# A change to a kernel

A Trainium2 kernel in raw Bass. Each change is traced through the code before it is run; then its result is given, and at the end why.

## The inputs

From the reference program:

~~~python
D_MODEL = 1024
BATCH = 1
SEQ = 256
DEPTH = 1
RWKV_HEADS = 8
RWKV_HD = 64
RWKV_W = RWKV_HEADS * RWKV_HD
DECAY_LORA = 64
ICLR_LORA = 64
VRES_LORA = 32
GATE_LORA = 128
LNX_EPS = 64e-5
SB_HEADS = 8
SB_HD = 64
SB_W = SB_HEADS * SB_HD
SB_BLOCK = 128
MEM_LEN = 256
MEM_HEADS = 4
MEM_HD = 128
MEM_W = MEM_HEADS * MEM_HD
N_BRANCH = 3
BRANCH_W = 512
D_FF = 2816
CONV_W = 3
NORM_EPS = 1e-6
RWKV_SPLITS = (RWKV_W, RWKV_W, RWKV_W, DECAY_LORA, ICLR_LORA, GATE_LORA)
RWKV_COLS = sum(RWKV_SPLITS)
IN_COLS = RWKV_COLS + 3 * SB_W + MEM_W + N_BRANCH * D_MODEL
D_MIX = D_MODEL
ATTN_HEADS = 8
ATTN_HD = 64
ATTN_W = ATTN_HEADS * ATTN_HD
MOBA_BLOCK = 256
MOBA_TOPK = 3
Q_BLOCK = 128
REC_HEADS = 4
REC_DK = 128
REC_DV = 128
REC_W = REC_HEADS * REC_DK
REC_VW = REC_HEADS * REC_DV
REC_CHUNK = 64
PEER_HEADS = 8
PEER_NKEYS = 128
PEER_N = PEER_NKEYS * PEER_NKEYS
PEER_DKEY = 256
PEER_TOPK = 16
PEER_TOKEN_BLOCK = 128
IN_COLS_2 = sum(IN_WIDTHS)
_drawn_inputs = setup_inputs
def setup_inputs(seed=0):
    out = dict(first_inputs(seed))
    for name, value in second_inputs(seed + 1).items():
        if name != "x":
            out[name + "_2"] = value
    return out
def setup_inputs(seed=0):
    import zlib
    import numpy as np
    out = dict(_drawn_inputs(seed))
    spreads = {}
    factors = {'decay_w2': 6.478,
     'iclr_a0': 4.214,
     'k_k': 29.915,
     'k_a': 2.948,
     'lnx_g': 13.854,
     'lnx_b': 30.951,
     'sb_q_norm_g': 18.298,
     'sb_k_norm_g': 15.928,
     'mem_norm_g': 8.0,
     'mem_q_norm_g': 8.0,
     'mem_k_norm_g': 8.0,
     'conv_b': 11.8,
     'rec_lb_logits_2': 3.026,
     'rec_norm_g_2': 46.088,
     'norm2_g_2': 47.09,
     'norm2_g': 4.732,
     'norm1_g_2': 2.788}
    for name, (base, spread) in spreads.items():
        noise = np.random.default_rng([zlib.crc32(name.encode()), seed]).standard_normal(out[name].shape)
        drawn = base * np.exp(spread * noise) if base else spread * noise
        out[name] = __import__('jax').numpy.asarray(drawn.astype(out[name].dtype))
    for name, factor in factors.items():
        out[name] = (out[name] * factor).astype(out[name].dtype)
    return out
~~~

## The kernel

This version passes the check below. Parts that the changes do not touch are left out, as marked.

~~~python
import numpy as np
import concourse.bass as bass
from concourse import mybir
F32 = mybir.dt.float32
U32 = mybir.dt.uint32
F32R = mybir.dt.float32r
ALU = mybir.AluOpType
ACT = mybir.ActivationFunctionType
AX = mybir.AxisListType
P = 128
T = 256
D = 1024
KT = D // P
RH, RHD = 8, 64
SH, SHD = 8, 64
MH, MHD = 4, 128
MEM = 256
FF = 2816
FT = FF // P
BH, BHD = 8, 64
GH = 4
NK, TOPK, PH = 128, 16, 8
SLOTS = 4
PAGE = 8 * P
BIG = 3.0e38
DECAY_SCALE = -float(np.exp(-0.5))
N_IN_A, N_SBV, N_MK, N_MV, N_GATE = 26, 4, 4, 4, 24
N_BR, N_OUT, N_UP, N_DOWN = 12, 8, 2 * FT, FT
N_IN2, N_TOK2, N_OUT2, N_WQ = 20, 8, 8, 16
STAGES = ["in_a", "sbv", "mk", "mv", "gate", "branch", "out", "up", "down", "in2", "tok2", "out2", "wq"]
COUNTS = [N_IN_A, N_SBV, N_MK, N_MV, N_GATE, N_BR, N_OUT, N_UP, N_DOWN, N_IN2, N_TOK2, N_OUT2, N_WQ]
PAGE0 = {s: sum(COUNTS[:i]) for i, s in enumerate(STAGES)}
N_PAGES = sum(COUNTS)
SPLIT0 = PAGE0["branch"]
TILED = [s for s in STAGES if s not in ("branch", "down")]
TILE0 = {s: sum(COUNTS[STAGES.index(x)] for x in TILED[:i]) for i, s in enumerate(TILED)}
VECS = [("mu", 14), ("norm1_g", 8), ("decay_w0", 4), ("iclr_a0", 4), ("k_k", 4), ("k_a", 4), ("r_k", 4),
# ... lines 38 to 40 left out
VCOL = {n: sum(c for _, c in VECS[:i]) for i, (n, _) in enumerate(VECS)}
N_VEC = sum(c for _, c in VECS)
LEVELS = [1, 2, 4, 8, 16, 32, 64]
C_IDENT, C_ONES, C_BLK64, C_INCL, C_STRICT, C_SUFFIX, C_LEVEL = [P * i for i in range(7)]
C_ALIBI = C_LEVEL + P * len(LEVELS)
C_IOTA = C_ALIBI + 2 * T
N_CONST = C_IOTA + TOPK
SQ = {n: i + 1 for i, n in enumerate(["kk", "bonus", "sbq", "sbk", "mq", "mk", "gn_var", "hn"])}
SUM = {n: i + 1 for i, n in enumerate(["kk", "bonus", "sbq", "sbk", "mq", "mk", "gn_mean", "gn_var", "hn"])}
ROOT = {n: i + 1 for i, n in enumerate(["kk", "sbq", "sbk", "mq", "mk", "gn_var", "hn"])}
HEAD0 = {"mem": 0, "moba": MH}
def constants():
    c = np.zeros((P, N_CONST), np.float32)
    p, f = np.arange(P)[:, None], np.arange(P)[None, :]
    c[:, C_IDENT:C_IDENT + P] = p == f
    c[:, C_ONES:C_ONES + P] = 1
    c[:, C_BLK64:C_BLK64 + P] = p // 64 == f // 64
    c[:, C_INCL:C_INCL + P] = f >= p
    c[:, C_STRICT:C_STRICT + P] = f > p
    c[:, C_SUFFIX:C_SUFFIX + P] = p >= f
    for i, h in enumerate(LEVELS):
        c[:, C_LEVEL + P * i:C_LEVEL + P * (i + 1)] = (p // (2 * h) == f // (2 * h)) & (p % (2 * h) < h) & (f % (2 * h) >= h)
    s = np.arange(T)[None, :]
    for tt in range(2):
        t = p + P * tt
        c[:, C_ALIBI + T * tt:C_ALIBI + T * (tt + 1)] = np.where(s <= t, s - t, -1e30)
    c[:, C_IOTA:C_IOTA + TOPK] = np.arange(TOPK)
    return c
def build(nc, A):
    sems = {}
    def S(name):
        if name not in sems:
            sems[name] = nc.semaphore(name).__enter__()
        return sems[name]
    def sb(name, shape, dt=F32):
        return nc.sbuf_tensor(name, shape, dt).__enter__()[tuple(slice(None) for _ in shape)]
# ... lines 77 to 81 left out
    ARENA = 41200
    bank = [nc.psum_tensor(f"bank{i}", [P, 512], F32).__enter__() for i in range(8)]
    def room(name, size):
        space = nc.sbuf_tensor(name, [P, size], F32)
        whole = space.__enter__()
        def at(off, *shape):
            n = int(np.prod(shape))
            assert off + n <= size, (name, off, n)
            v = whole[:, off:off + n]
            if len(shape) == 2:
                v = v.rearrange("p (a b) -> p a b", b=shape[1])
            if len(shape) == 3:
                v = v.rearrange("p (a b c) -> p a b c", b=shape[1], c=shape[2])
            if len(shape) == 4:
                v = v.rearrange("p (a b c d) -> p a b c d", b=shape[1], c=shape[2], d=shape[3])
            return v
        return space, at
    space1, at = room("arena_mix", ARENA)
    def two(ap, b):
        return ap.rearrange("p (a b) -> p a b", b=b)
    def cst(c, n=P):
        return const[:, c:c + n]
    ident, ones, blk64 = cst(C_IDENT), cst(C_ONES), cst(C_BLK64)
    def many(ap, n):
        return ap.unsqueeze(1).broadcast_to([ap.shape[0], n, ap.shape[1]])
    def each(ap, n):
        return ap.unsqueeze(2).broadcast_to([ap.shape[0], ap.shape[1], n])
    def V(name, i=0):
        return vec[:, VCOL[name] + i:VCOL[name] + i + 1]
# ... lines 111 to 123 left out
    AR = at(W0 + 11264, 4, 2, 2, P)
# ... lines 125 to 130 left out
    Y = at(W0 + 16664, 4, T)
    free = [W0 + 512 * i for i in range(14)] + [W0 + 17688, W0 + 18200] + [2048 + 512 * i for i in range(6)] \
        + [512 * i for i in range(4)] + [11776 + 8 * T + 512 * i for i in range(6)]
    MT, DD, DT, PP, CT, RB, KA, RK = ([at(free[4 * b + g], 4, P) for g in range(4)] for b in range(8))
# ... lines 135 to 151 left out
    YS_AT = W0 + 13400
    ys_space = [nc.sbuf_tensor("under_ys", [P, YS_AT - 2 * SLOTS * PAGE - 2 * KT * T], F32)] \
        + [nc.sbuf_tensor(n, [P, 12, T], F32R) for n in ("ys_hi", "ys_lo")]
# ... lines 155 to 157 left out
    ff_space = [nc.sbuf_tensor(n, [P, FT, T], F32R) for n in ("ff_hi", "ff_lo")]
# ... lines 159 to 183 left out
    ATT = {"mem": 0, "moba": 1}
# ... lines 185 to 189 left out
    htok = at3(10496, 2, D)
# ... lines 191 to 199 left out
    UVS = 8
    e_act, e_gelu = at3(13812, UVS), at3(13820, UVS)
    gate_p = at3(13828, 2, P)
    eidx = at3(14084, 2, P).bitcast(U32)
    uv = [at3(14340 + 2 * D * i, 2 * D) for i in range(UVS - 3)] + [at3(2 * D * i, 2 * D) for i in range(3)]
    yt = at3(24580, 2, D)
    junk = at3(26628, D)
    diag = at3(27652, UVS, P)
    def done(eng, ins, sem, n):
        ins.then_inc(S(sem), 1)
        eng.wait_ge(S(sem), n)
    def chain(eng, name):
        n = [0]
        def step(ins):
            n[0] += 1
            done(eng, ins, name, n[0])
        return step
    def barrier(eng, k):
        eng.drain().then_inc(S("phase_done"), 1)
        eng.wait_ge(S("phase_done"), 3 * k)
    block = nc.Block().__enter__()
    @block.sync
    def _(sp):
        sp.dma_start(const[:, :], A["const"]).then_inc(S("const_in"), 16)
        sp.dma_start(vec[:, :], A["vec"]).then_inc(S("vec_in"), 16)
        sp.dma_start(x[:, :, :], A["xT"]).then_inc(S("x_in"), 16)
        def load(slot, page, n):
            sp.dma_start(ring[:, slot, :], page).then_inc(S(f"page_in{slot}"), 16)
        def reload(sem, first, at, n, i=None):
            page = first + n
            sp.wait_ge(S(sem), at + n + 1 if i is None else i * SLOTS + at + n + 1)
            src = A["pages"][page] if i is None else A["pages"][bass.ds(i * SLOTS + page, 1)].rearrange("o p c -> (o p) c")
            load(page % SLOTS, src, 1)
        for s in range(SLOTS):
            load(s, A["pages"][s], 1)
        for sem, first, end, at in (("page_done", SLOTS, SPLIT0 + SLOTS, 0), ("lo_ready", SPLIT0 + SLOTS, N_PAGES, 0)):
# ... lines 236 to 245 left out
    def _(pe):
        mm = nc.tensor.matmul
        def page_ready(page, i=None):
            if page >= SPLIT0:
                n = page - SPLIT0 + 1
                pe.wait_ge(S("lo_ready"), n if i is None else i * SLOTS + n)
                return
            n = page // SLOTS + 1
            pe.wait_ge(S(f"page_in{page % SLOTS}"), 16 * n if i is None else i * 16 + 16 * n)
        def products(page, hi, lo):
            slot = page % SLOTS
            if page < SPLIT0:
                return [(ring[:, slot, :], hi)]
            return [(w_hi[:, slot, :], hi), (w_hi[:, slot, :], lo), (w_lo[:, slot, :], hi)]
        def linear(stage, src, by_token=False, part=None):
            first, n = part or (0, COUNTS[STAGES.index(stage)])
            page0, tile0 = PAGE0[stage] + first, TILE0[stage] + first
            def one(b, i=None):
                page, tile = page0 + b, tile0 + b
                page_ready(page, i)
                pe.wait_ge(S("tile_taken"), tile + 1 if i is None else i * SLOTS + tile + 1)
                out, ways = bank[page % SLOTS], products(page, src, x_lo)
                for tt in range(2 if by_token else 1):
                    for k in range(KT):
                        for n_, (w, y) in enumerate(ways):
                            w, y = w[:, k * P:(k + 1) * P], y[:, k, :]
                            flags = dict(start=k == 0 and n_ == 0, stop=k == KT - 1 and n_ == len(ways) - 1)
                            if by_token:
                                last = mm(out[:, tt * P:(tt + 1) * P], y[:, tt * P:(tt + 1) * P], w, **flags)
                            else:
                                last = mm(out[:, 0:T], w, y, **flags)
                last.then_inc(S("page_done"), 1)
            groups = n // SLOTS
            if groups > 1:
                with pe.Fori(0, groups) as i:
                    for b in range(SLOTS):
                        one(b, i)
            else:
                for b in range(groups * SLOTS):
                    one(b)
            for b in range(groups * SLOTS, n):
                one(b)
        def wide(page0, n, hi, lo=None):
            for k in range(n):
                page_ready(page0 + k)
                ways = products(page0 + k, hi, lo)
                for j in range(KT):
                    for n_, (w, y) in enumerate(ways):
                        last = mm(bank[j][:, 0:T], w[:, j * P:(j + 1) * P], y[:, k, :], start=k == 0 and n_ == 0,
                                  stop=k == n - 1 and n_ == len(ways) - 1)
                last.then_inc(S("page_done"), 1)
        def norm_sum(i):
            pe.wait_ge(S("norm_sq"), i + 1)
            for k in range(KT):
                last = mm(bank[4][:, 0:T], ones, norm_at[i][0][:, k, :], start=k == 0, stop=k == KT - 1)
            last.then_inc(S("norm_sum"), 1)
        def head_sum(name, mat, src, b0, wait=True):
            if wait:
                pe.wait_ge(S("head_sq"), SQ[name])
            for j in range(2):
                last = mm(bank[b0 + j][:, :], mat, src[:, 2 * j:2 * j + 2, :], start=True, stop=True)
            last.then_inc(S("head_sum"), 1)
# ... lines 308 to 341 left out
        for tt in range(2):
            for ft in range(4):
                last = nc.tensor.transpose(bank[4 + tt][:, ft * P:(ft + 1) * P], raw_v[:, ft, tt * P:(tt + 1) * P], ident)
        last.then_inc(S("vtok"), 1)
        pe.wait_ge(S("scaled"), 1)
        for ft in range(4):
            nc.tensor.transpose(bank[6][:, ft * P:(ft + 1) * P], bT[:, ft, 0:P], ident)
            last = nc.tensor.transpose(bank[7][:, ft * P:(ft + 1) * P], kT[:, ft, 0:P], ident)
        last.then_inc(S("bktok"), 1)
        barrier(pe, 1)
# ... lines 352 to 361 left out
        for G in range(4):
            pe.wait_ge(S("inv_start"), G + 1)
            pe.wait_ge(S("pairs_read"), 4 + G + 1)
            for hh in range(4):
                last = nc.tensor.transpose(bank[2 * G][:, hh * P:(hh + 1) * P], DT[G][:, hh, :], ident)
            last.then_inc(S("inv_flip"), 1)
        for lv in range(6):
            for G in range(4):
                if lv == 0:
                    pe.wait_ge(S("inv_flip_copied"), G + 1)
                else:
                    pe.wait_ge(S("inv"), 4 * (lv - 1) + G + 1)
                pe.wait_ge(S("cross"), 4 * lv + G + 1)
# ... lines 375 to 386 left out
        for c in range(2):
            for h in range(8):
# ... lines 389 to 391 left out
                if c:
                    last = mm(out, AR[o:o + 64, ft, 1, 0, :], S1[o:o + 64, ft, :], start=False, stop=True)
            last.then_inc(S("g_up"), 1)
            pe.wait_ge(S("g_copied"), c + 1)
# ... lines 396 to 399 left out
            for h in range(8):
                g, hh, ft, o = 2 * c + h // 4, h % 4, h // 2, (h % 2) * 64
                out = bank[2][o:o + 64, ft * P:(ft + 1) * P]
                mm(out, Us[:, h * 64:h * 64 + 64], RB[g][:, hh, :], start=True, stop=False)
                last = mm(out, Vtok[:, c, h * 64:h * 64 + 64], RK[g][:, hh, :], start=False, stop=c == 0)
                if c:
                    last = mm(out, S1[o:o + 64, ft, :], AR[o:o + 64, ft, 1, 1, :], start=False, stop=True)
            last.then_inc(S("y_up"), 1)
            if c == 0:
                for h in range(8):
                    ft, o = h // 2, (h % 2) * 64
                    out = bank[3][o:o + 64, ft * 64:(ft + 1) * 64]
                    mm(out, Btok[:, h * 64:h * 64 + 64], Us[:, h * 64:h * 64 + 64], start=True, stop=False)
                    last = mm(out, Ktok[:, h * 64:h * 64 + 64], Vtok[:, 0, h * 64:h * 64 + 64], start=False, stop=True)
                last.then_inc(S("state_up"), 1)
                pe.wait_ge(S("state_done"), 1)
                pe.wait_ge(S("y_copied"), 1)
        pe.wait_ge(S("y_copied"), 2)
        head_sum("gn_mean", blk64, Y, 4, wait=False)
        head_sum("gn_var", blk64, Vtok_sq, 6)
        barrier(pe, 2)
# ... lines 421 to 429 left out
        for h in range(SH):
# ... lines 431 to 434 left out
            mm(bank[b][:, 0:P], cst(C_SUFFIX), sbb[:, h, 0:P], start=True, stop=True)
            mm(bank[b][:, P:T], cst(C_SUFFIX), sbb[:, h, P:T], start=True, stop=False)
            mm(bank[b][:, P:T], ones, sbb[:, h, T:zc], start=False, stop=True)
            mm(bank[b][:, T:zc], cst(C_SUFFIX), sbb[:, h, T:zc], start=True, stop=True).then_inc(S("sbc_up"), 1)
        linear("gate", hn, part=(16, 4))
        pe.wait_ge(S("sb_attn"), 1)
        for h in range(SH):
# ... lines 442 to 444 left out
            mm(out[:, 0:P], v0, sba[:, h, 0:P], start=True, stop=True)
            mm(out[:, P:T], v0, sba[:, h, P:T], start=True, stop=False)
            mm(out[:, P:T], v1, sba[:, h, T:zc], start=False, stop=True).then_inc(S("sbo_up"), 1)
        pe.wait_ge(S("sbo_taken"), 1)
        def att_score(name, n, hd, q, k, h):
            ft, o = h // (P // hd), (h % (P // hd)) * hd
            for tt in range(2):
                last = mm(bank[4 + h % 2][:, tt * T:(tt + 1) * T], q[o:o + hd, ft, tt * P:(tt + 1) * P], k[o:o + hd, ft, :],
                          start=True, stop=True)
            last.then_inc(S("att_s"), 1)
        def att_out(name, n, hd, q, k, v, h):
            ft, o = h // (P // hd), (h % (P // hd)) * hd
            pe.wait_ge(S("att_p"), HEAD0[name] + h + 1)
            for tt in range(2):
                for mt in range(2):
                    last = nc.tensor.transpose(bank[6][:, mt * T + tt * P:mt * T + (tt + 1) * P],
                                               att_p[ATT[name]][h % 2][:, tt, mt * P:(mt + 1) * P], ident)
            last.then_inc(S("att_t"), 1)
            if h + 2 < n:
# ... lines 464 to 494 left out
        for page in range(PAGE0["tok2"], PAGE0["tok2"] + N_TOK2, 2):
            page_ready(page + 1)
            pe.wait_ge(S("tile_taken"), TILE0["tok2"] + page - PAGE0["tok2"] + 2)
            slot = page % SLOTS
            ways = [(x_hi, w_hi), (x_lo, w_hi), (x_hi, w_lo)]
            for tt in range(2):
                for k in range(KT):
                    for n_, (y, w) in enumerate(ways):
                        last = mm(bank[slot + tt][:, 0:2 * P], y[:, k, tt * P:(tt + 1) * P], w[:, slot:slot + 2, k * P:(k + 1) * P],
                                  start=k == 0 and n_ == 0, stop=k == KT - 1 and n_ == len(ways) - 1)
            last.then_inc(S("page_done"), 2)
# ... lines 506 to 509 left out
        for lv in range(9):
            pe.wait_ge(S("h_sides"), lv + 1)
            if lv:
                pe.wait_ge(S("h_added"), lv)
            ql, kl = (hq, hk) if lv == 0 else (hQ, hK)
            for tt in range(2 if lv < 8 else 1):
                for h in range(GH):
                    s0, t0 = (tt * P, tt * P) if lv < 8 else (0, P)
                    last = mm(bank[tt][:, h * P:(h + 1) * P], kl[:, h, s0:s0 + P], ql[:, h, t0:t0 + P], start=True, stop=True)
            last.then_inc(S("h_pairs"), 1)
            if lv < BH:
                att_out(*moba, lambda ft, mt, o: tok2[:, ft, mt, o:o + 64], lv)
        pe.wait_ge(S("h_added"), 9)
        for h in range(GH):
            out = bank[2 + h // 2]
            c0 = (h % 2) * T
            mm(out[:, c0:c0 + P], tok2[:, 4 + h, 0, :], hacc[:, 0, h, :], start=True, stop=True)
            mm(out[:, c0 + P:c0 + T], tok2[:, 4 + h, 1, :], hacc[:, 1, h, :], start=True, stop=False)
            last = mm(out[:, c0 + P:c0 + T], tok2[:, 4 + h, 0, :], hx[:, h, :], start=False, stop=True)
        last.then_inc(S("h_out"), 1)
        head_sum("hn", ones, hE, 0)
        barrier(pe, 8)
        linear("out2", x_hi)
        barrier(pe, 9)
        norm_sum(4)
        pe.wait_ge(S("norm_out"), 5)
        for tt in range(2):
            for k in range(KT):
                last = nc.tensor.transpose(bank[4 + 2 * tt + k // 4][:, (k % 4) * P:(k % 4 + 1) * P], hn[:, k, tt * P:(tt + 1) * P],
                                           ident)
        last.then_inc(S("htok_up"), 1)
        pe.wait_ge(S("subk_in"), 16)
        for c in range(4):
            linear("wq", x_hi, part=(4 * c, 4))
            pe.wait_ge(S("tile_taken"), SLOTS + TILE0["wq"] + 4 * c + 4)
            if c == 0:
                pe.wait_ge(S("htok_in"), 1)
            if c >= 2:
                pe.wait_ge(S("score_taken"), 2 * c - 2)
            for tt in range(2):
                for i in range(4):
                    hc = 4 * c + i
                    last = mm(bank[4 + (2 * c + tt) % 4][:, i * NK:(i + 1) * NK], qp[:, hc, tt * P:(tt + 1) * P], subk[:, hc, :],
                              start=True, stop=True)
                last.then_inc(S("score_up"), 1)
        for tt in range(2):
            y = bank[2 * tt:2 * tt + 2]
            def add(slot, i, start, stop):
                pe.wait_ge(S("diag_ready"), i)
                for j in range(2):
                    last = mm(y[j][:, :], diag[:, slot, :], uv[slot][:, D + j * 512:D + (j + 1) * 512], start=start, stop=stop)
                last.then_inc(S("row_used"), 1)
            for s in range(UVS):
                add(s, tt * P + s + 1, s == 0, False)
            with pe.Fori(1, P // UVS - 1) as i:
                for s in range(UVS):
                    add(s, i * UVS + tt * P + s + 1, False, False)
            for s in range(UVS):
                add(s, tt * P + P - UVS + s + 1, False, s == UVS - 1)
        pe.wait_ge(S("y_tok"), 1)
        for tt in range(2):
            for k in range(KT):
                last = nc.tensor.transpose(bank[4 + k // 2][:, (k % 2) * T + tt * P:(k % 2) * T + (tt + 1) * P],
                                           yt[:, tt, k * P:(k + 1) * P], ident)
        last.then_inc(S("y_feat"), 1)
        norm_sum(5)
    @block.scalar
    def _(act):
        step = chain(act, "act_step")
        A_ = nc.scalar.activation
        act.dma_start(at(W0 + 4096, KT, T), A["memT"]).then_inc(S("mem_in"), 16)
        act.dma_start(lora_w[0:64, 0, :], A["decay_w2"]).then_inc(S("lora_w_in"), 16)
        act.dma_start(lora_w[64:128, 0, :], A["iclr_a2"]).then_inc(S("lora_w_in"), 16)
        act.dma_start(lora_w[:, 1, :], A["gate_g2"]).then_inc(S("lora_w_in"), 16)
        def norm_root(i):
            act.wait_ge(S("norm_mean"), i + 1)
            A_(norm_at[i][1], norm_at[i][1], ACT.Sqrt).then_inc(S("norm_root"), 1)
        def head_root(name, dst):
            act.wait_ge(S("head_mean"), ROOT[name])
            A_(dst, dst, ACT.Sqrt).then_inc(S("head_root"), 1)
        def high(page, i=None):
            n = 16 * (page // SLOTS + 1)
            act.wait_ge(S(f"page_in{page % SLOTS}"), n if i is None else i * 16 + n)
            act.wait_ge(S("page_done"), page - 3 if i is None else i * SLOTS + page - 3)
            A_(w_hi[:, page % SLOTS, :], ring[:, page % SLOTS, :], ACT.Copy).then_inc(S("hi_ready"), 1)
        def high_ahead(page, i=None):
            if page >= SPLIT0 and page + 3 < N_PAGES:
                high(page + 3, i)
        def take(stage, dst, func=ACT.Copy, part=None):
            first, n = part or (0, COUNTS[STAGES.index(stage)])
            page0 = PAGE0[stage] + first
            dst = dst[:, first:first + n, :]
            def one(b, i=None):
                page = page0 + b
                high_ahead(page, i)
                act.wait_ge(S("page_done"), page + 1 if i is None else i * SLOTS + page + 1)
                out = dst[:, b, :] if i is None else dst[:, bass.ds(i * SLOTS + b, 1), :]
                src = bank[page % SLOTS][:, 0:T]
                A_(out, src if i is None else src.unsqueeze(1), func).then_inc(S("tile_taken"), 1)
            groups = n // SLOTS
            if page0 + n == N_PAGES:
                groups -= 1
            if groups > 1:
                with act.Fori(0, groups) as i:
                    for b in range(SLOTS):
                        one(b, i)
            else:
                for b in range(groups * SLOTS):
                    one(b)
            for b in range(groups * SLOTS, n):
                one(b)
        def flat(v):
            return v.rearrange("p a b c -> p a (b c)")
# ... lines 623 to 659 left out
        for tt in range(2):
# ... lines 661 to 700 left out
        def att_exp(name, h):
            act.wait_ge(S("att_z"), HEAD0[name] + h + 1)
            for tt in range(2):
                last = A_(att_p[ATT[name]][h % 2][:, tt, :], att_z[ATT[name]][h % 2][:, tt, :], ACT.Exp, bias=att_m[ATT[name]][h % 2][:, tt:tt + 1],
                          accum_out=att_s[ATT[name]][h % 2][:, tt:tt + 1])
            last.then_inc(S("att_e"), 1)
        def att_take(name, hd, dst, h):
            ft, o = h // (P // hd), (h % (P // hd)) * hd
            act.wait_ge(S("att_t"), HEAD0[name] + h + 1)
            A_(att_t[ATT[name]][h % 2], two(bank[6][:, :], T), ACT.Copy).then_inc(S("att_tc"), 1)
            act.wait_ge(S("att_o"), HEAD0[name] + h + 1)
            A_(dst[o:o + hd, ft, :], bank[7][o:o + hd, 0:T], ACT.Copy).then_inc(S("att_oc"), 1)
# ... lines 713 to 725 left out
        page0 = PAGE0["up"]
        with act.Fori(0, N_UP // 4) as i:
            for b in range(4):
                high_ahead(page0 + b, i)
                if b == 0:
                    act.wait_ge(S("glu_done"), i * 2 + 2)
                act.wait_ge(S("page_done"), i * 4 + page0 + b + 1)
                cw = vec[:, bass.ds(i * 4 + VCOL["conv_w2"] + b, 1)]
                cb = vec[:, bass.ds(i * 4 + VCOL["conv_b"] + b, 1)]
                A_(conv_u[:, b, :], bank[(page0 + b) % SLOTS][:, 0:T], ACT.Identity, bias=cb, scale=cw)\
                    .then_inc(S("conv_centre"), 1)
# ... lines 737 to 776 left out
        for tt in range(2):
            for j in range(2):
                last = A_(htok[:, tt, j * 512:(j + 1) * 512], bank[4 + 2 * tt + j][:, :], ACT.Copy)
        last.then_inc(S("htok_in"), 1)
        for c in range(4):
# ... lines 782 to 786 left out
        def soft_exp(j):
            act.wait_ge(S("soft_in"), j + 1)
            A_(soft[:, j, :], soft[:, j, :], ACT.Exp, accum_out=rsum[:, j:j + 1]).then_inc(S("soft_exp"), 1)
        soft_exp(0)
        soft_exp(1)
        for j in range(2 * PH):
            with act.Fori(0, TOPK // UVS) as i:
                for s in range(UVS):
                    act.wait_ge(S("dot_ready"), i * UVS + j * TOPK + s + 1)
                    A_(e_gelu[:, s:s + 1], e_act[:, s:s + 1], ACT.Gelu).then_inc(S("gelu_ready"), 1)
            if j + 2 < 2 * PH:
                soft_exp(j + 2)
        act.wait_ge(S("row_used"), 2 * P)
        for tt in range(2):
            for j in range(2):
# ... lines 802 to 805 left out
    def _(dve):
        step = chain(dve, "dve_step")
        v = nc.vector
        tt_ = v.tensor_tensor
        stt = v.scalar_tensor_tensor
        ts = v.tensor_scalar
        def norm(i, src, gain, dst, out_sem="norm_out"):
            nsq, nroot, ninv = norm_at[i]
            tt_(nsq, src, src, ALU.mult).then_inc(S("norm_sq"), 1)
            dve.wait_ge(S("norm_sum"), i + 1)
            ts(nroot, bank[4][:, 0:T], 1.0 / D, 1e-6, ALU.mult, ALU.add).then_inc(S("norm_mean"), 1)
            dve.wait_ge(S("norm_root"), i + 1)
            step(v.reciprocal(ninv, nroot))
            for k in range(KT):
                last = stt(dst[:, k, :], src[:, k, :], V(gain, k), ninv, ALU.mult, ALU.mult)
            if i in (2, 3, 4):
                step(last)
                last = split(dst)
            last.then_inc(S(out_sem), 1)
        def split(src):
            step(v.tensor_copy(x_hi, src))
            return tt_(x_lo, src, x_hi.bitcast(F32), ALU.subtract)
        def head_inv(name, src, sq, root, b0, scale, eps):
            tt_(sq, src, src, ALU.mult).then_inc(S("head_sq"), 1)
            head_mean(name, root, b0, scale, eps)
            head_recip(name, root)
        def head_mean(name, root, b0, scale, eps):
            dve.wait_ge(S("head_sum"), SUM[name])
            for j in range(2):
                last = ts(root[:, 2 * j:2 * j + 2, :], two(bank[b0 + j][:, :], T), scale, eps, ALU.mult, ALU.add)
            last.then_inc(S("head_mean"), 1)
        def head_recip(name, root):
            dve.wait_ge(S("head_root"), ROOT[name])
            step(v.reciprocal(root, root))
# ... lines 840 to 847 left out
        tt_(shift_d[:, :, 1:T], proj[:, 0:14, 0:T - 1], proj[:, 0:14, 1:T], ALU.subtract)
        step(ts(shift_d[:, :, 0:1], proj[:, 0:14, 0:1], -1.0, None, ALU.mult))
        for i in list(range(12, 14)) + list(range(12)):
            last = stt(proj[:, i, :], shift_d[:, i, :], V("mu", i), proj[:, i, :], ALU.mult, ALU.add)
        done(dve, last, "shifted", 1)
        for ft in range(4):
            last = ts(kk[:, ft, :], raw_k[:, ft, :], V("k_k", ft), None, ALU.mult)
        step(last)
        tt_(tmp2, kk, kk, ALU.mult).then_inc(S("head_sq"), 1)
# ... lines 857 to 910 left out
        head_recip("sbk", inv_at["sbk"])
        step(stt(sq, sq, V("sb_q_g"), inv_at["sbq"], ALU.mult, ALU.mult))
        stt(sk, sk, V("sb_k_g"), inv_at["sbk"], ALU.mult, ALU.mult)
        ts(sq, sq, SHD ** -0.5, None, ALU.mult)
        head_mean("mq", inv_at["mq"], 6, 1.0 / MHD, 1e-6)
        head_mean("mk", inv_at["mk"], 4, 1.0 / MHD, 1e-6)
        head_recip("mq", inv_at["mq"])
        head_recip("mk", inv_at["mk"])
        stt(mq, mq, V("mem_q_g"), inv_at["mq"], ALU.mult, ALU.mult)
        stt(mk, mk, V("mem_k_g"), inv_at["mk"], ALU.mult, ALU.mult)
        barrier(dve, 1)
        strict, incl = many(cst(C_STRICT), 2), many(cst(C_INCL), 2)
        for side in range(2):
            for G in range(4):
                dve.wait_ge(S("pairs"), 4 * side + G + 1)
                for q in range(2):
                    pb = bank[2 * G + q][:, :].rearrange("p (h s t) -> p h s t", h=2, s=2)
                    hs = slice(q, 4, 2)
                    if side == 0:
                        stt(MT[G][:, hs, :], pb[:, :, 0, :], -1.0, strict, ALU.mult, ALU.mult)
                        last = tt_(RB[G][:, hs, :], pb[:, :, 1, :], incl, ALU.mult)
                    else:
                        tt_(KA[G][:, hs, :], pb[:, :, 0, :], strict, ALU.mult)
                        last = tt_(RK[G][:, hs, :], pb[:, :, 1, :], incl, ALU.mult)
                done(dve, last, "pairs_read", 4 * side + G + 1)
                if side == 0:
                    step(tt_(DT[G], MT[G], many(cst(C_LEVEL), 4), ALU.mult))
                    tt_(DT[G], DT[G], many(ident, 4), ALU.add).then_inc(S("inv_start"), 1)
                    tt_(CT[G], MT[G], many(cst(C_LEVEL + P), 4), ALU.mult).then_inc(S("cross"), 1)
        for lv in range(6):
# ... lines 941 to 952 left out
        for j in range(2):
            last = stt(Y[:, 2 * j:2 * j + 2, :], two(bank[4 + j][:, :], T), -1.0 / RHD, Y[:, 2 * j:2 * j + 2, :], ALU.mult, ALU.add)
        step(last)
        head_inv("gn_var", Y, Vtok_sq, tmp2, 6, 1.0 / RHD, 64e-5)
        step(tt_(Y, Y, tmp2, ALU.mult))
        for ft in range(4):
            last = ts(Y[:, ft, :], Y[:, ft, :], V("lnx_g", ft), V("lnx_b", ft), ALU.mult, ALU.add)
        step(last)
        step(tt_(Y, Y, bonus, ALU.add))
# ... lines 962 to 964 left out
        for half in range(2):
            r = slice(4 * half, 4 * half + 4)
            dve.wait_ge(S("sbz_taken"), 4 * half + 4)
            stt(sba[:, r, :], sbz[:, r, :], -1.0, sbz[:, r, :], ALU.mult, ALU.min).then_inc(S("sb_negabs"), 1)
            dve.wait_ge(S("sb_log"), half + 1)
            step(stt(sbb[:, r, :], sbz[:, r, :], 0.0, sba[:, r, :], ALU.max, ALU.add))
            tt_(sbb[:, r, 0:P], sbb[:, r, 0:P], strict8(4), ALU.mult)
            tt_(sbb[:, r, T:zc], sbb[:, r, T:zc], strict8(4), ALU.mult).then_inc(S("sb_soft"), 1)
# ... lines 973 to 975 left out
        dve.wait_ge(S("sbc_taken"), SH)
        ts(sba[:, :, :], sba[:, :, :], 0.0, None, ALU.min).then_inc(S("sb_logit"), 1)
        dve.wait_ge(S("sb_exp"), 1)
        tt_(sba[:, :, 0:P], sba[:, :, 0:P], strict8(8), ALU.mult)
        tt_(sba[:, :, T:zc], sba[:, :, T:zc], strict8(8), ALU.mult).then_inc(S("sb_attn"), 1)
        def att_logits(name, scale, bias, h):
            z, m = att_z[ATT[name]][h % 2], att_m[ATT[name]][h % 2]
            dve.wait_ge(S("att_s"), HEAD0[name] + h + 1)
            src = two(bank[4 + h % 2][:, :], T)
            if bias is None:
                step(ts(z, src, scale, None, ALU.mult))
            else:
                step(stt(z, src, scale, two(bias[:, h, :], T), ALU.mult, ALU.add))
            step(v.reduce_max(m, z, AX.X))
            ts(m, m, -1.0, None, ALU.mult).then_inc(S("att_z"), 1)
        def att_share(name, h):
            dve.wait_ge(S("att_e"), HEAD0[name] + h + 1)
            step(v.reciprocal(att_r[ATT[name]][h % 2], att_s[ATT[name]][h % 2]))
            tt_(att_p[ATT[name]][h % 2], att_p[ATT[name]][h % 2], each(att_r[ATT[name]][h % 2], T), ALU.mult).then_inc(S("att_p"), 1)
# ... lines 995 to 1004 left out
        for n in range(3):
            dve.wait_ge(S("page_done"), PAGE0["branch"] + 4 * (n + 1))
            for j in range(KT):
                if n == 0:
                    last = tt_(merged[:, j, :], bank[j][:, 0:T], gates[:, j, :], ALU.mult)
                else:
                    gj = gates[:, 8 * n + j, :]
                    last = tt_(gj, bank[j][:, 0:T], gj, ALU.mult)
            done(dve, last, "branch_read", n + 1)
            if n:
                last = tt_(merged, merged, gates[:, 8 * n:8 * n + 8, :], ALU.add)
            else:
                last = dve.drain()
            if n == 2:
# ... lines 1019 to 1021 left out
        def add_tiles(stage):
            for j in range(KT):
                page = PAGE0[stage] + j
                dve.wait_ge(S("page_done"), page + 1)
                tt_(x[:, j, :], bank[page % SLOTS][:, 0:T], x[:, j, :], ALU.add).then_inc(S("tile_taken"), 1)
# ... lines 1027 to 1029 left out
        for _ in range(2):
            dve.drain().then_inc(S("glu_done"), 1)
        with dve.Fori(0, N_UP // 4) as i:
            for b in range(4):
                src = bank[(PAGE0["up"] + b) % SLOTS]
                w1 = vec[:, bass.ds(i * 4 + VCOL["conv_w1"] + b, 1)]
                w0 = vec[:, bass.ds(i * 4 + VCOL["conv_w0"] + b, 1)]
                dve.wait_ge(S("conv_centre"), i * 4 + b + 1)
                stt(conv_u[:, b, 1:T], src[:, 0:T - 1], w1, conv_u[:, b, 1:T], ALU.mult, ALU.add).then_inc(S("conv_tap"), 1)
                dve.wait_ge(S("conv_tap"), i * 4 + b + 1)
                stt(conv_u[:, b, 2:T], src[:, 0:T - 2], w0, conv_u[:, b, 2:T], ALU.mult, ALU.add).then_inc(S("tile_taken"), 1)
            for pr in range(2):
                dve.wait_ge(S("glu_sig"), i * 2 + pr + 1)
# ... lines 1043 to 1045 left out
                dve.wait_ge(S("glu_silu"), i * 6 + 3 * pr + 2)
                hi = ff_hi[:, bass.ds(i * 2 + pr, 1), :]
                v.tensor_copy(hi, glu[:, pr:pr + 1, :]).then_inc(S("glu_silu"), 1)
                dve.wait_ge(S("glu_silu"), i * 6 + 3 * pr + 3)
                tt_(ff_lo[:, bass.ds(i * 2 + pr, 1), :], glu[:, pr:pr + 1, :], hi.bitcast(F32), ALU.subtract)\
                    .then_inc(S("glu_done"), 1)
        barrier(dve, 5)
# ... lines 1053 to 1057 left out
        for h in range(BH):
            ts(bias_h[:, h, :], cst(C_ALIBI, 2 * T), 2.0 ** (-8.0 * (h + 1) / BH), None, ALU.mult)
        tt_(lbv[:, 0:4], vec[:, VCOL["lb0"]:VCOL["lb0"] + 4], vec[:, VCOL["lb1"]:VCOL["lb1"] + 4], ALU.subtract)\
            .then_inc(S("lb_diff"), 1)
        dve.wait_ge(S("h_sig"), 1)
        step(ts(lbv[:, 8:12], lbv[:, 4:8], -1.0, 1.0, ALU.mult, ALU.add))
        for h in range(GH):
            last = ts(hf[:, h, :], hE[:, h, :], lbv[:, 8 + h:9 + h], lbv[:, 4 + h:5 + h], ALU.mult, ALU.add)
        done(dve, last, "h_f", 1)
        ts(hk, hf, -1.0, 1.0, ALU.mult, ALU.add)
        tt_(hq, hQ, pj[:, 0:4, :], ALU.mult)
        tt_(pj[:, 8:12, :], hK, pj[:, 8:12, :], ALU.mult).then_inc(S("h_sides"), 1)
# ... lines 1070 to 1076 left out
        def level_diff(lv):
            half = (LEVELS + [P])[lv - 1]
            cb = hcum.rearrange("p h (b c) -> p (h b) c", c=2 * half)
            eb = hE.rearrange("p h (b c) -> p (h b) c", c=2 * half)
            step(tt_(eb, cb, cb[:, :, half - 1:half].broadcast_to([P, cb.shape[1], 2 * half]), ALU.subtract))
            stt(hE, hE, -1.0, hE, ALU.mult, ALU.min).then_inc(S("h_diff"), 1)
        def level_add(lv):
            dve.wait_ge(S("h_pairs"), lv + 1)
            if lv == 0:
                for tt in range(2):
                    last = tt_(hacc[:, tt, :, :], two(bank[tt][:, :], P), many(ident, 4), ALU.mult)
            elif lv < 8:
                for tt in range(2):
# ... lines 1090 to 1092 left out
                for tt in range(2):
                    last = tt_(hacc[:, tt, :, :], hacc[:, tt, :, :], hmul[:, 4 * tt:4 * tt + 4, :], ALU.add)
            else:
                last = v.tensor_copy(hx, two(bank[0][:, :], P))
            done(dve, last, "h_added", lv + 1)
# ... lines 1098 to 1114 left out
        for h in range(GH):
            last = stt(hf[:, h, :], hf[:, h, :], V("rec_g", h), hE[:, h, :], ALU.mult, ALU.mult)
        step(last)
        step(tt_(cat[:, 4:8, :], hf, pj[:, 8:12, :], ALU.mult))
# ... lines 1119 to 1123 left out
        norm(4, x, "norm2_g_2", hn)
        def rank(j):
            tt, h = j // PH, j % PH
            dve.wait_ge(S("score_taken"), 2 * (h // 2) + tt + 1)
            hs = (2 * h, 2 * h + 1)
            sc = [scores[:, tt, hc, :] for hc in hs]
            wk = [work[:, i * NK:(i + 1) * NK] for i in range(2)]
            for i in range(2):
                last = v.max(top_v[:, i, 0:8], sc[i])
            step(last)
            for i in range(2):
                v.max_index(top_i[:, i, 0:8], top_v[:, i, 0:8], sc[i])
            for i in range(2):
                last = v.match_replace(wk[i], top_v[:, i, 0:8], sc[i], -BIG)
            step(last)
            for i in range(2):
                last = v.max(top_v[:, i, 8:16], wk[i])
            step(last)
            for i in range(2):
                v.max_index(top_i[:, i, 8:16], top_v[:, i, 8:16], wk[i])
            step(tt_(two(cand, TOPK), each(top_v[:, 0, :], TOPK), many(top_v[:, 1, :], TOPK), ALU.add))
            v.tensor_copy(top_f, top_i)
            step(v.max(sel_v[:, 0:8], cand))
            v.max_index(pos_u[:, 0:8], sel_v[:, 0:8], cand)
            step(v.match_replace(work, sel_v[:, 0:8], cand, -BIG))
            step(v.max(sel_v[:, 8:16], work))
            step(v.max_index(pos_u[:, 8:16], sel_v[:, 8:16], work))
            ts(soft[:, j, :], sel_v, sel_v[:, 0:1], None, ALU.subtract).then_inc(S("soft_in"), 1)
            ts(place_u[:, 0, :], pos_u, 4, None, ALU.logical_shift_right)
            step(ts(place_u[:, 1, :], pos_u, 15, None, ALU.bitwise_and))
            step(v.tensor_copy(place_f, place_u))
            for i in range(2):
                last = tt_(eqm[:, i, :, :], each(place_f[:, i, :], TOPK), many(cst(C_IOTA, TOPK), TOPK), ALU.is_equal)
            step(last)
            for i in range(2):
                last = tt_(eqm[:, i, :, :], eqm[:, i, :, :], many(top_f[:, i, :], TOPK), ALU.mult)
            step(last)
            step(v.reduce_sum(key_f, eqm.rearrange("p i a b -> p (i a) b"), AX.X))
            step(stt(key_f[:, 0:TOPK], key_f[:, 0:TOPK], float(NK), key_f[:, TOPK:2 * TOPK], ALU.mult, ALU.add))
            done(dve, v.tensor_copy(eidx[:, tt, h * TOPK:(h + 1) * TOPK], key_f[:, 0:TOPK]), "rows_ready", j + 1)
        def experts(j):
            tt, h = j // PH, j % PH
            dve.wait_ge(S("soft_exp"), j + 1)
            step(v.reciprocal(rinv, rsum[:, j:j + 1]))
            step(ts(gate_p[:, tt, h * TOPK:(h + 1) * TOPK], soft[:, j, :], rinv, None, ALU.mult))
            with dve.Fori(0, TOPK // UVS) as i:
                for s in range(UVS):
                    n = j * TOPK + s
                    dve.wait_ge(S(f"row_in{s}"), i * 16 + ((n // UVS) + 1) * 16)
                    stt(junk, uv[s][:, 0:D], 1.0, htok[:, tt, :], ALU.mult, ALU.mult, accum_out=e_act[:, s:s + 1])\
                        .then_inc(S("dot_ready"), 1)
                    dve.wait_ge(S("gelu_ready"), i * UVS + n + 1)
                    ts(diag[:, s, :], ident, e_gelu[:, s:s + 1], gate_p[:, tt, bass.ds(i * UVS + h * TOPK + s, 1)],
                       ALU.mult, ALU.mult).then_inc(S("diag_ready"), 1)
        rank(0)
        rank(1)
        dve.wait_ge(S("htok_in"), 1)
        for j in range(2 * PH):
            experts(j)
            if j + 2 < 2 * PH:
                rank(j + 2)
        dve.wait_ge(S("y_feat"), 1)
        for k in range(4):
            last = tt_(x[:, 2 * k:2 * k + 2, :], two(bank[4 + k][:, :], T), x[:, 2 * k:2 * k + 2, :], ALU.add)
        step(last)
        norm(5, x, "normf_g", hn, "final_out")
    @block.gpsimd
    def _(pool):
        def low(n, i=None):
            slot = (SPLIT0 + n) % SLOTS
            pool.wait_ge(S("hi_ready"), n + 1 if i is None else i * SLOTS + n + 1)
            nc.gpsimd.tensor_tensor(w_lo[:, slot, :], ring[:, slot, :], w_hi[:, slot, :].bitcast(F32), ALU.subtract)\
                .then_inc(S("lo_ready"), 1)
        def gather(n):
            slot, tt, m = n % UVS, n // P, n % P
            if n % TOPK == 0:
                pool.wait_ge(S("rows_ready"), n // TOPK + 1)
            if slot >= UVS - 3 and n < UVS:
                pool.wait_ge(S("score_up"), 4 if slot == UVS - 3 else 8)
            if n >= UVS:
                pool.wait_ge(S("row_used"), n - UVS + 1)
            nc.gpsimd.indirect_dma_start(out=uv[slot], out_offset=None, in_=A["experts"],
                                         in_offset=bass.IndirectOffsetOnAxis(ap=eidx[:, tt, m:m + 1], axis=0))\
                .then_inc(S(f"row_in{slot}"), 16)
        split_pages = N_PAGES - SPLIT0
        early = UVS - 2
        rounds = (split_pages - SLOTS) // SLOTS
        with pool.Fori(0, rounds) as i:
            for n in range(SLOTS):
                low(n, i)
        for n in range(rounds * SLOTS, split_pages):
            if n == split_pages - SLOTS:
                for g in range(early):
                    gather(g)
            low(n)
        for g in range(early, 2 * P):
            gather(g)
    block.__exit__(None, None, None)
def kernel(**inputs):
    import concourse.bacc as _bacc
    from concourse.bass_utils import run_bass_kernel_spmd as _run
    a = {k: np.asarray(v) for k, v in inputs.items()}
    def feat(m):
        r, f = m.shape
        return np.ascontiguousarray(m.reshape(r, f // P, P).transpose(2, 1, 0))
    def cols(m):
        i, o = m.shape
        return m.reshape(i // P, P, o // P, P).transpose(2, 1, 0, 3).reshape(o // P, P, i)
    def rows(m):
        return m.reshape(m.shape[0] // P, P, m.shape[1])
    w_in, w_up, kv, w2 = a["w_in"][0], a["w_up"][0], a["w_mem_kv"][0], a["w_in_2"][0]
    up = cols(w_up)
    up = np.stack([up[:FT], up[FT:]], axis=1).reshape(2 * FT, P, D)
    pages = np.concatenate([
        cols(w_in[:, 0:1792]), cols(w_in[:, 1792:2816]), cols(w_in[:, 3328:3840]),
        cols(w_in[:, 2816:3328]), cols(kv[:, 0:512]), cols(kv[:, 512:1024]), cols(w_in[:, 3840:6912]),
        rows(a["w_branch"][0].reshape(1536, D)), cols(a["w_out"][0]), up, rows(a["w_down"][0]),
        cols(w2[:, 1536:2560]), cols(w2[:, 3072:3584]), cols(w2[:, 0:1024]),
        cols(w2[:, 1024:1536]), cols(w2[:, 2560:3072]), cols(a["w_out_2"][0]), cols(a["peer_wq_2"][0])], axis=0)
    assert pages.shape == (N_PAGES, P, PAGE), pages.shape
    def vcol(m):
        return m.reshape(-1, P).T
    def pairs(m):
        t = m.reshape(2, FT, P).transpose(1, 0, 2).reshape(2 * FT, P)
        return t.T
    lb = a["rec_lb_logits_2"]
    vec = np.concatenate([
        vcol(a["shift_mu"]), vcol(a["norm1_g"]), vcol(a["decay_w0"]), vcol(a["iclr_a0"]), vcol(a["k_k"]), vcol(a["k_a"]),
        vcol(a["r_k"]), vcol(a["lnx_g"]), vcol(a["lnx_b"]), vcol(np.tile(a["sb_q_norm_g"][0], 2)),
        vcol(np.tile(a["sb_k_norm_g"][0], 2)), vcol(a["mem_norm_g"]), vcol(a["mem_q_norm_g"]), vcol(a["mem_k_norm_g"]),
        vcol(a["norm2_g"]), pairs(a["conv_w"][0, 0]), pairs(a["conv_w"][0, 1]), pairs(a["conv_w"][0, 2]), pairs(a["conv_b"][0]),
        vcol(a["norm1_g_2"]), vcol(lb[0]), vcol(lb[1]), vcol(a["rec_norm_g_2"]), vcol(a["norm2_g_2"]), vcol(a["normf_g_2"])],
        axis=1)
    sub = a["peer_subkeys_2"][0].reshape(N_WQ, NK, P).transpose(2, 0, 1)
    dram = {
        "const": constants(), "vec": vec, "xT": feat(a["x"][0]), "memT": feat(a["mem"][0]), "pages": pages,
        "decay_w2": a["decay_w2"][0], "iclr_a2": a["iclr_a2"][0], "gate_g2": a["gate_g2"][0], "subkT": sub,
        "experts": np.concatenate([a["peer_u_2"][0], a["peer_v_2"][0]], axis=1),
    }
    nc = _bacc.Bacc("TRN2", target_bir_lowering=False, num_devices=1)
    arrays, args = {}, {}
    for name, arr in dram.items():
        arr = np.ascontiguousarray(arr)
        arrays[f"in_{name}"] = arr
        args[name] = nc.dram_tensor(f"in_{name}", arr.shape, mybir.dt.from_np(arr.dtype), kind="ExternalInput").ap()
    args["out"] = nc.dram_tensor("out_T", (P, KT, T), F32, kind="ExternalOutput").ap()
    build(nc, args)
    r = _run(nc, [arrays], core_ids=[0])
    out = r.results[0]["out_T"]
    return np.ascontiguousarray(out.transpose(2, 1, 0).reshape(1, T, D))
~~~

## The check

Each version is built for the chip and then run in the instruction-level simulator with its race detector on. The run must end, and the outputs must be finite and agree with the reference within bounds. A version can fail by a data race, a semaphore race, a deadlock, NaN or inf, wrong values, a read of memory that it has not written, or a refusal by the build. The simulator fills memory that was never written with NaN and refuses most reads of bytes that still belong to an earlier tile. The race detector takes semaphore waits and drains, with what follows from them, as order. Queue order serves between TensorE's matmuls and transposes, except in the row-tile case below; on another engine it does not order a compute instruction's write after an earlier compute instruction's read, whatever the distance. It also counts as data races, when nothing orders them, two engines on one PSUM bank and 32-partition quadrant, reads included; two matmuls from different row tiles of one tiling mode into one bank and quadrant; and two Pool instructions in which different Q7 cores both read or both write the same 16 partitions, the cores being counted from each operand's start partition. A wait on an engine's compute instruction covers its earlier compute instructions. Most reads of SBUF or PSUM bytes last written under another tensor's name are refused, padding included.

## Change 1, to the kernel above

~~~diff
--- before.py
+++ after.py
@@ -554,8 +554,10 @@
                 last.then_inc(S("score_up"), 1)
         for tt in range(2):
             y = bank[2 * tt:2 * tt + 2]
-            def add(slot, i, start, stop):
+            def add(slot, i, start, stop, g=None, at=0):
                 pe.wait_ge(S("diag_ready"), i)
+                turn = tt * (P // UVS) + 1
+                pe.wait_ge(S(f"val_in{slot}"), (g if g is not None else 0) * 16 + (turn + (0 if g is not None else at)) * 16)
                 for j in range(2):
                     last = mm(y[j][:, :], diag[:, slot, :], uv[slot][:, D + j * 512:D + (j + 1) * 512], start=start, stop=stop)
                 last.then_inc(S("row_used"), 1)
@@ -563,9 +565,9 @@
                 add(s, tt * P + s + 1, s == 0, False)
             with pe.Fori(1, P // UVS - 1) as i:
                 for s in range(UVS):
-                    add(s, i * UVS + tt * P + s + 1, False, False)
+                    add(s, i * UVS + tt * P + s + 1, False, False, g=i)
             for s in range(UVS):
-                add(s, tt * P + P - UVS + s + 1, False, s == UVS - 1)
+                add(s, tt * P + P - UVS + s + 1, False, s == UVS - 1, at=P // UVS - 1)
         pe.wait_ge(S("y_tok"), 1)
         for tt in range(2):
             for k in range(KT):
@@ -1201,10 +1203,15 @@
             if slot >= UVS - 3 and n < UVS:
                 pool.wait_ge(S("score_up"), 4 if slot == UVS - 3 else 8)
             if n >= UVS:
-                pool.wait_ge(S("row_used"), n - UVS + 1)
-            nc.gpsimd.indirect_dma_start(out=uv[slot], out_offset=None, in_=A["experts"],
+                pool.wait_ge(S("dot_ready"), n - UVS + 1)
+            nc.gpsimd.indirect_dma_start(out=uv[slot][:, 0:D], out_offset=None, in_=A["keys"],
                                          in_offset=bass.IndirectOffsetOnAxis(ap=eidx[:, tt, m:m + 1], axis=0))\
                 .then_inc(S(f"row_in{slot}"), 16)
+            if n >= UVS:
+                pool.wait_ge(S("row_used"), n - UVS + 1)
+            nc.gpsimd.indirect_dma_start(out=uv[slot][:, D:2 * D], out_offset=None, in_=A["values"],
+                                         in_offset=bass.IndirectOffsetOnAxis(ap=eidx[:, tt, m:m + 1], axis=0))\
+                .then_inc(S(f"val_in{slot}"), 16)
         split_pages = N_PAGES - SPLIT0
         early = UVS - 2
         rounds = (split_pages - SLOTS) // SLOTS
@@ -1258,7 +1265,7 @@
     dram = {
         "const": constants(), "vec": vec, "xT": feat(a["x"][0]), "memT": feat(a["mem"][0]), "pages": pages,
         "decay_w2": a["decay_w2"][0], "iclr_a2": a["iclr_a2"][0], "gate_g2": a["gate_g2"][0], "subkT": sub,
-        "experts": np.concatenate([a["peer_u_2"][0], a["peer_v_2"][0]], axis=1),
+        "keys": a["peer_u_2"][0], "values": a["peer_v_2"][0],
     }
     nc = _bacc.Bacc("TRN2", target_bir_lowering=False, num_devices=1)
     arrays, args = {}, {}
~~~

### Trace

1. The hunks, in order.
   - PE `add` gains `g` and `at`, computes `turn`, and waits on `val_in{slot}` before the two matmuls that read `diag[:, slot, :]` and `uv[slot][:, D:2D]` into `y`.
   - The Fori call passes `g=i`. The closing calls pass `at=P // UVS - 1`.
   - Pool `gather`: the key half `uv[slot][:, 0:D]` comes from `A["keys"]`, waits on `dot_ready` instead of `row_used`, and raises `row_in{slot}`.
   - Pool `gather`: the value half `uv[slot][:, D:2 * D]` comes from `A["values"]`, waits on `row_used`, and raises `val_in{slot}`.
   - Host: `experts` is replaced by two DRAM arrays, `keys` and `values`.

2. Values of the PE wait. UVS is 8, so P // UVS is 16 and row n is use n // 8 of its slot, needing 16 * (n // 8 + 1). With tt = 0, `turn` = 1.
   - The first eight adds wait for 16.
   - The Fori runs i = 1..14 and waits for i * 16 + 16. At i = 7, rows 56..63 need 128, which matches.
   - The closing adds wait for (1 + 15) * 16 = 256, and rows 120..127 need 256.
   - With tt = 1, `turn` = 17: the first adds wait for 272 (row 128 is use 16), the Fori starts at 16 + 272 = 288, and the last adds wait for (17 + 15) * 16 = 512, the total of 32 gathers per slot. No off-by-one exists.

3. Values of the DVE wait on `row_in`. `i * 16 + ((n // UVS) + 1) * 16` with n = 16j + s gives 16 for row 0, 32 for row 8, and 512 for row 255 (j = 15, i = 1: 16 + 31 * 16 = 512). One key DMA per row still adds 16, so the counts remain right.

4. Could two DMAs in flight share one semaphore, which the Trainium skill's DMA page warns about? Key gather n + 8 is issued after `dot_ready` >= n + 1. That increment comes from the `stt` that follows the wait on the full `row_in` count for row n. Value gather n + 8 is issued after `row_used` >= n + 1, and the PE reached that only past its full `val_in` wait for row n. Each semaphore has at most one DMA outstanding, so this closes.

5. Write-after-read on `uv`. The key half is read only by `stt(junk, uv[s][:, 0:D], ...)`. Row n's read increments `dot_ready` to n + 1, and gather n + 8 waits for (n + 8) - 8 + 1 = n + 1. The value half is read only by the PE, whose second matmul raises `row_used` to n + 1, and the value gather waits for that same number. Both halves are protected.

6. First use of the slots. For n < 8 neither reuse wait is issued. The `score_up` waits for slots 5, 6 and 7 stand before both DMAs of the row in one program, so the value half inherits them. `rows_ready` also precedes both and orders the `eidx` read. Each half is written under the `uv` view before its reader waits.

7. Operands. Each destination is [128, 1024] fp32 with a contiguous last dimension. The sources are separate arrays with D columns, so an axis-0 index steps one 1024-element row. Columns D..2D of the old table were `peer_v_2`, now `values`. No SBUF is added. Eight semaphores are new. The full count of names cannot be formed from the printed parts, but the printed names are far below the 256 that the skill's overview gives.

8. Deadlock? Value gather n + 7 on Pool blocks for `row_used` >= n, which needs rows 0..n-1 added. Those rows need their values (issued earlier) and their diagonals, which need their keys (issued earlier). `rows_ready` 3 for row 32 comes from `rank(2)` after `experts(0)`, which needs only rows 0..15. The early gathers use rows 0..5 and have no reuse wait. No cycle appears.

9. The old `row_used` wait stood ahead of the DMA that DVE waits for. Did it protect anything besides `uv`? DVE writes `ts(diag[:, s, :], ident, e_gelu..., gate_p...)` for every row, with eight slots, and the PE reads `diag[:, slot, :]`. Row n + 8 overwrites the diagonal of row n. Formerly DVE waited on `row_in` for row n + 8, whose DMA followed `row_used` >= n + 1, so the PE's matmuls of row n were finished.

10. The same path now, with row 8 over row 0. Pool waits for `dot_ready` >= 1 and issues key gather 8. Every earlier value gather (rows 0..7) had n < UVS and no `row_used` wait. DVE waits on `row_in0` >= 32, runs the dot, waits on `gelu_ready` >= 9, and writes `diag[:, 0, :]`. ACT raised `gelu_ready` after `dot_ready` >= 9 and never waits on the PE there. The PE's read of `diag[:, 0, :]` for row 0 waits on `diag_ready` >= 1 and `val_in0` >= 16, and nothing sends its completion to DVE before that write.

11. Does Pool's order supply it for later rows? For row 16 over row 8, key gather 16 follows value gather 15, which waited for `row_used` >= 8, covering rows 0..7. Row 8's add requires 9. For row 255 over row 247, value gather 254 waited for 247, covering rows 0..246, while 248 is required. The chain is always one row short, and for row 8 it has no `row_used` wait at all.

12. Could another wait of DVE close it? Inside `experts` the waits are `soft_exp`, `row_in`, `gelu_ready` and its own `dve_step`. `soft_exp` comes from ACT, whose `row_used` wait comes only after all rows. `rank` waits on `score_taken`, an earlier stage. None carries the add of row n, so the write and the read remain unordered.

13. Other small buffers in the loop. `e_act[:, s]` is rewritten after DVE waited on `gelu_ready` for the previous row in that slot. `e_gelu[:, s]` is rewritten by ACT after a `dot_ready` increment that follows DVE's earlier `ts`, and the wait covers earlier instructions. `gate_p` and `eidx` use distinct columns per row. The ACT read of the y banks still waits for `row_used` 2 * P. These close.

14. Weighing. The one fault is the write of `diag` against the PE's earlier read. It exists for every row from 8 on, on the semaphore graph alone, even if the DMA latency makes the PE finish first in time. If the PE lags, wrong values would follow, but the race detector meets the unordered pair regardless. Forecast: a data race on `diag`, first at slot 0 when row 8 replaces row 0.

Verdict before the run: it fails with a data race (chance of passing: 5 in 100).

### Result

The version failed with a data race.

~~~text
RaceCondition: Single-core race (core 0)
WRITE(arena_block2) without proper synchronization with prior op READ(arena_block2) which is PE instruction #4672, but this WRITE is only synchronized with PE instructions through #4670.
Prior Instruction I-3677 :  PE Matmult out=[dt.float32@bank1_set:[[512, 128], [1, 512]]] in=[dt.float32@arena_block2_set+15876:[[28912, 128], [1, 512]], dt.float32@arena_block2_set+27652:[[28912, 128], [1, 128]]] start_tensor_calc=True stop_tensor_calc=False tile_size=(128, 128) tile_position=(0, 0)  update:S[row_used]++1
Current Instruction I-6691 : DVE TensorScalarPtr out=[dt.float32@arena_block2_set+27652:[[28912, 128], [1, 128]]] in=[dt.float32@const_set:[[2192, 128], [1, 128]], dt.float32@arena_block2_set+13820:[[28912, 128], [1, 1]], dt.float32@arena_block2_set:R[DVE_tmp_6696][[28912, 128], [1, 1]]] op0=AluOpType.mult reverse0=False op1=AluOpType.mult reverse1=False apply_transpose=False is_tensor_scalar_addr=False is_scalar_tensor_tensor=False is_tensor_tensor_scan=False negate_second_output=False  update:S[diag_ready]++1
~~~

## Why change 1 failed

Another version passed the same check. Against the failing version:

~~~diff
--- before.py
+++ after.py
@@ -1168,15 +1168,16 @@
             dve.wait_ge(S("soft_exp"), j + 1)
             step(v.reciprocal(rinv, rsum[:, j:j + 1]))
             step(ts(gate_p[:, tt, h * TOPK:(h + 1) * TOPK], soft[:, j, :], rinv, None, ALU.mult))
-            with dve.Fori(0, TOPK // UVS) as i:
-                for s in range(UVS):
-                    n = j * TOPK + s
-                    dve.wait_ge(S(f"row_in{s}"), i * 16 + ((n // UVS) + 1) * 16)
-                    stt(junk, uv[s][:, 0:D], 1.0, htok[:, tt, :], ALU.mult, ALU.mult, accum_out=e_act[:, s:s + 1])\
-                        .then_inc(S("dot_ready"), 1)
-                    dve.wait_ge(S("gelu_ready"), i * UVS + n + 1)
-                    ts(diag[:, s, :], ident, e_gelu[:, s:s + 1], gate_p[:, tt, bass.ds(i * UVS + h * TOPK + s, 1)],
-                       ALU.mult, ALU.mult).then_inc(S("diag_ready"), 1)
+            for m in range(TOPK):
+                n, s = j * TOPK + m, m % UVS
+                dve.wait_ge(S(f"row_in{s}"), ((n // UVS) + 1) * 16)
+                stt(junk, uv[s][:, 0:D], 1.0, htok[:, tt, :], ALU.mult, ALU.mult, accum_out=e_act[:, s:s + 1])\
+                    .then_inc(S("dot_ready"), 1)
+                dve.wait_ge(S("gelu_ready"), n + 1)
+                if n >= UVS:
+                    dve.wait_ge(S("row_used"), n - UVS + 1)
+                ts(diag[:, s, :], ident, e_gelu[:, s:s + 1], gate_p[:, tt, h * TOPK + m:h * TOPK + m + 1],
+                   ALU.mult, ALU.mult).then_inc(S("diag_ready"), 1)
         rank(0)
         rank(1)
         dve.wait_ge(S("htok_in"), 1)
~~~

The deciding rule is the checker's: a write must be ordered after an earlier read on another engine by waits. The read is the second matmul of `add(0, ...)` for row 0: `start_tensor_calc=True`, bank1, `uv` offset 15876 = 14340 + 1024 + 512, and `diag` slot 0 at 27652. The DVE write goes to the same 27652, through `ts(diag[:, s, :], ...)`, likely for row 8.

Before change 1, `row_in0` for row 8 implied `row_used` >= 1, because Pool waited on it before its only DMA for that row. The change moved that wait behind the key DMA. DVE can now pass `row_in0` >= 32 and `gelu_ready` >= 9 while row 0's matmul is unfinished. Value gathers 0 to 7 have no `row_used` wait, so Pool's order supplies nothing either.

The repair's `if n >= UVS: dve.wait_ge(S("row_used"), n - UVS + 1)` asks for 1 at row 8 and 248 at row 255, which is the add that last read the slot. It is a cure. The unrolled loop gives it a plain `n`.

On a chip the diagonal could also be overwritten while PE reads it, giving wrong sums: the Trainium skill's architecture page calls unsynchronised access by independent engines a real hazard. How often that would happen was not run.

The trace in hindsight. Step 10 decided it, naming row 8 over row 0 in `diag[:, 0, :]`; the message shows that slot and the opening matmul. Step 9 gave the protection that was lost. Step 11's chain recounts correctly: value gather 15 waits for 8 where row 8's add gives 9, and value gather 254 waits for 247 where 248 is needed.

The recounts of steps 2 and 3 (256, 288 and 512) hold. The passing version leaves the `val_in` waits and both halves of `gather` as they were, so its pass supports steps 2 and 4 to 8 under the checker. Step 7 left the semaphore total open because lines are left out; the pass settles it for the build.

To carry over. When a DMA is split and its buffer-reuse wait moves behind the first half, list every other buffer whose reuse relied on that wait through the DMA's completion, here `diag`, and check that each still has a wait reaching its last reader.
